# A change to a kernel

A Trainium2 kernel in raw Bass for eight cores. Each change is traced through the code before it is run; then its result is given, and at the end why.

## The inputs

From the reference program:

~~~python
D_MODEL = 2048
BATCH = 2
SEQ = 4096
DEPTH = 1
ROPE_THETA = 500000.0
EPS = 1e-6
A_GROUPS = 8
A_GROUP_DIM = 128
A_WIDTH = A_GROUPS * A_GROUP_DIM
CHUNK = 128
B_HEADS = 8
B_KV_HEADS = 2
B_HEAD_DIM = 128
B_WIDTH = B_HEADS * B_HEAD_DIM
IDX_HEADS = 16
IDX_DIM = 64
TOPK_MAX = 256
Q_BLOCK = 128
M_HEADS = 4
M_HEAD_DIM = 256
M_WIDTH = M_HEADS * M_HEAD_DIM
MEM_LEN = 256
SPLIT_SIZES = (
    A_WIDTH, A_WIDTH, A_WIDTH,
    B_WIDTH, B_KV_HEADS * B_HEAD_DIM, B_KV_HEADS * B_HEAD_DIM,
    B_WIDTH,
    IDX_HEADS * IDX_DIM, IDX_DIM, IDX_HEADS,
    M_WIDTH, M_WIDTH,
    D_MODEL, D_MODEL, D_MODEL,
)
D_IN = sum(SPLIT_SIZES)
SPLIT_OFFSETS = tuple(int(o) for o in np.cumsum(SPLIT_SIZES)[:-1])
def setup_inputs(seed: int = 0) -> dict:
    key = jax.random.key(seed)
    ks = jax.random.split(key, 24)
    f32 = jnp.float32
    nrm = lambda k, shape, scale: jax.random.normal(k, shape, f32) * scale
    L = DEPTH
    return {
        'x': jax.random.normal(ks[0], (BATCH, SEQ, D_MODEL), f32),
        'mem': jax.random.normal(ks[1], (BATCH, MEM_LEN, D_MODEL), f32),
        'positions': jnp.arange(SEQ, dtype=jnp.int32)[None, :]
                     + jax.random.randint(ks[2], (BATCH, 1), 0, 1024, dtype=jnp.int32),
        'norm_gain': 1.0 + nrm(ks[3], (L, D_MODEL), 0.01),
        'w_in': nrm(ks[4], (L, D_MODEL, D_IN), D_MODEL ** -0.5),
        'gmlp_ln_gain': 1.0 + nrm(ks[5], (L, A_WIDTH), 0.01),
        'gmlp_ln_bias': nrm(ks[6], (L, A_WIDTH), 0.01),
        'spatial_w': nrm(ks[7], (L, A_GROUPS, CHUNK, CHUNK), CHUNK ** -0.5),
        'spatial_b': 1.0 + nrm(ks[8], (L, A_GROUPS, CHUNK), 0.1),
        'w_branch_a': nrm(ks[9], (L, A_WIDTH, D_MODEL), A_WIDTH ** -0.5),
        'q_norm_gain': 1.0 + nrm(ks[10], (L, B_HEAD_DIM), 0.01),
        'k_norm_gain': 1.0 + nrm(ks[11], (L, B_HEAD_DIM), 0.01),
        'idx_k_ln_gain': 1.0 + nrm(ks[12], (L, IDX_DIM), 0.01),
        'idx_k_ln_bias': nrm(ks[13], (L, IDX_DIM), 0.01),
        'w_branch_b': nrm(ks[14], (L, B_WIDTH, D_MODEL), B_WIDTH ** -0.5),
        'mem_norm_gain': 1.0 + nrm(ks[15], (L, D_MODEL), 0.01),
        'w_mem_kv': nrm(ks[16], (L, D_MODEL, 2 * M_WIDTH), D_MODEL ** -0.5),
        'mem_q_norm_gain': 1.0 + nrm(ks[17], (L, M_HEAD_DIM), 0.01),
        'mem_k_norm_gain': 1.0 + nrm(ks[18], (L, M_HEAD_DIM), 0.01),
        'w_branch_m': nrm(ks[19], (L, M_WIDTH, D_MODEL), M_WIDTH ** -0.5),
        'w_out': nrm(ks[20], (L, D_MODEL, D_MODEL), D_MODEL ** -0.5),
    }
~~~

## The kernel

This version passes the check below. Parts that the changes do not touch are left out, as marked.

~~~python
import numpy as np
import concourse.bass as bass
import concourse.mybir as mybir
from concourse.bass_utils import run_bass_kernel_spmd
F32 = mybir.dt.float32
BF16 = mybir.dt.bfloat16
I32 = mybir.dt.int32
AF = mybir.ActivationFunctionType
ALU = mybir.AluOpType
AX = mybir.AxisListType
D = 2048
SEQ = 4096
NB = 8
NOWN = NB * 128
# ... lines 15 to 38 left out
    def mark(self, *event):
        self.n += self.step
        self.table[event] = self.n
        return self.sem
    def at(self, *event):
        return self.sem, self.table[event] if self.counted else self.table.get(event, 1)
# ... lines 45 to 54 left out
        before, self.tenant[bank] = self.tenant[bank], drained
# ... lines 56 to 59 left out
class Mem:
# ... lines 61 to 63 left out
    def tile(self, name, free, dtype):
# ... lines 65 to 73 left out
        elif len(free) == 3:
            ap = ap.rearrange("p (a b c) -> p a b c", a=free[0], b=free[1], c=free[2])
        return ap
class Prog:
# ... lines 78 to 84 left out
        self.DVE = self.counter("dve_done")
        self.POOL = self.counter("pool_done")
# ... lines 87 to 107 left out
    def declare(self):
        def di(name, shape, dt=F32):
            return self.nc.dram_tensor(name, list(shape), dt, kind="ExternalInput").ap()
# ... lines 111 to 130 left out
        self.iq_d = self.nc.dram_tensor("iq_rows", [NB, 128, 1024], BF16, kind="Internal").ap()
        self.q_d = self.nc.dram_tensor("q_rows", [NB, 128, 1024], BF16, kind="Internal").ap()
        self.y = self.nc.dram_tensor("y", [NOWN, D], F32, kind="ExternalOutput").ap()
    def plan(self):
        m = self.m = Mem(self.nc)
        self.psum = self.nc.alloc_psum_tensor("ps", [128, 8, 512], F32)
        self.ident = m.tile("ident", [128], BF16)
# ... lines 138 to 142 left out
        self.iwf = m.tile("iwf", [NB, 16], F32)
# ... lines 144 to 190 left out
        self.diag = [m.tile(f"diag{i}", [16, 128], BF16) for i in range(2)]
# ... lines 192 to 214 left out
        self.qb.append(m.tile("qb1", [8, 128], BF16))
        self.zr = [m.tile(f"zr{i}", [512], BF16) for i in range(2)]
        zr_top = m.top
        self.relu.append(m.tile("relu2", [2, 512], BF16))
# ... lines 219 to 227 left out
        self.wbuf_late.append(m.tile("wl1", [16, 512], BF16))
# ... lines 229 to 239 left out
        self.vln = m.tile("vln", [NB, 1024], BF16)
# ... lines 241 to 254 left out
        self.sg.append(m.tile("sg2", [512], F32))
# ... lines 256 to 263 left out
        self.wbuf_late.append(m.tile("wl2", [16, 512], BF16))
# ... lines 265 to 270 left out
        self.wbuf_late.append(m.tile("wl3", [16, 512], BF16))
# ... lines 272 to 284 left out
        b, before = self.banks.take(name, drained)
# ... lines 286 to 303 left out
    def dve_const(self, e):
        e.memset(self.ones, 1.0).then_inc(self.DVE.mark("const", 0), 1)
        e.wait_ge(*self.POOL.at("const", 1))
        e.tensor_copy(out=self.ident, in_=self.identf).then_inc(self.DVE.mark("const", "all"), 1)
# ... lines 308 to 341 left out
    def pe_tr(self, e, t):
        e.wait_ge(*self.DVE.at("k", "xs", t))
        for half in range(2):
# ... lines 345 to 348 left out
            for c in range(8):
                kc = half * 8 + c
                i = e.transpose(out=pb[:, c * 128:(c + 1) * 128], in_=self.xs_of(t)[:, kc * 128:(kc + 1) * 128], identity=self.ident)
# ... lines 352 to 371 left out
    def pe_ktr(self, e, g):
        b, before = self.banks.take(("k", "ktr", g), (self.DVE, "k", "kT", g))
# ... lines 374 to 377 left out
        for h in range(2):
            for tt in range(4):
                i = e.transpose(out=pb[:, h * 512 + tt * 128:h * 512 + (tt + 1) * 128], in_=self.kn[g % 2][:, tt, h * 128:(h + 1) * 128], identity=self.ident)
        i.then_inc(self.PE.mark("k", "ktr", g), 1)
        b, before = self.banks.take(("k", "itr", g), (self.ACT, "k", "ikT", g))
# ... lines 383 to 386 left out
        for tt in range(4):
            i = e.transpose(out=pb[:, tt * 128:(tt + 1) * 128], in_=self.ikd[:, tt, :], identity=self.ident)
# ... lines 389 to 405 left out
    def act_keys(self, e, t):
# ... lines 407 to 411 left out
        if self.own(t):
            e.activation(out=self.iwf[:, t // 4, :], in_=ps[:, 320:336], func=AF.Copy, scale=float(0.25 * 0.125)).then_inc(self.ACT.mark("iw", t // 4), 1)
# ... lines 414 to 453 left out
    def dve_trig(self, e):
# ... lines 455 to 459 left out
        e.tensor_tensor(out=ang, in0=self.posf.unsqueeze(2).to_broadcast([128, 32, 24]), in1=self.row(R_INV).unsqueeze(1).to_broadcast([128, 32, 24]), op=ALU.mult).then_inc(self.DVE.mark("k", "tg", 0), 1)
        e.wait_ge(*self.DVE.at("k", "tg", 0))
        for which in range(2):
# ... lines 463 to 466 left out
            e.tensor_scalar(out=ki, in0=ang, scalar1=1.0 / (2 * PI), scalar2=None, op0=ALU.mult).then_inc(self.DVE.mark("k", "tg", 2 + which), 1)
# ... lines 468 to 470 left out
            e.scalar_tensor_tensor(out=rr, in0=kf, scalar=-2 * PI, in1=ang, op0=ALU.mult, op1=ALU.add).then_inc(self.DVE.mark("k", "tg", 6 + which), 1)
            e.wait_ge(*self.DVE.at("k", "tg", 6 + which))
            e.tensor_scalar(out=rr, in0=rr, scalar1=-PI, scalar2=PI, op0=ALU.max, op1=ALU.min).then_inc(self.DVE.mark("k", "ang", which), 1)
    def dve_xs(self, e, t):
# ... lines 475 to 482 left out
        e.scalar_tensor_tensor(out=self.xs_of(t), in0=self.x[t % 4], scalar=sm[:, 2:3], in1=self.gain, op0=ALU.mult, op1=ALU.mult).then_inc(self.DVE.mark("k", "xs", t), 1)
# ... lines 484 to 499 left out
    def dve_keys(self, e, t):
# ... lines 501 to 509 left out
        for h in range(2):
            e.scalar_tensor_tensor(out=self.kn[g % 2][:, tt, h * 128:(h + 1) * 128], in0=ps[:, h * 128:(h + 1) * 128], scalar=ks[:, 6 + h:7 + h], in1=self.row(R_GK), op0=ALU.mult, op1=ALU.mult).then_inc(self.DVE.mark("k", "kn", t, h), 1)
        e.tensor_scalar(out=self.ikc[g % 2][:, tt, :], in0=ps[:, 256:320], scalar1=ks[:, 0:1], scalar2=ks[:, 5:6], op0=ALU.subtract, op1=ALU.mult).then_inc(self.DVE.mark("k", "ikn", t), 1)
# ... lines 513 to 532 left out
    def pool_rope(self, e, ev, x1, x2, cos, sin, tmp, before):
        a, b, c, d = tmp
        if before is not None:
            e.wait_ge(*self.POOL.at(*before))
        e.tensor_tensor(out=a, in0=x1, in1=cos, op=ALU.mult).then_inc(self.POOL.mark(*ev, "r", 0), 1)
        e.tensor_tensor(out=b, in0=x2, in1=sin, op=ALU.mult).then_inc(self.POOL.mark(*ev, "r", 1), 1)
        e.tensor_tensor(out=c, in0=x2, in1=cos, op=ALU.mult).then_inc(self.POOL.mark(*ev, "r", 2), 1)
        e.tensor_tensor(out=d, in0=x1, in1=sin, op=ALU.mult).then_inc(self.POOL.mark(*ev, "r", 3), 1)
        e.wait_ge(*self.POOL.at(*ev, "r", 3))
        e.tensor_tensor(out=x1, in0=a, in1=b, op=ALU.subtract).then_inc(self.POOL.mark(*ev, "r", 4), 1)
        e.tensor_tensor(out=x2, in0=c, in1=d, op=ALU.add).then_inc(self.POOL.mark(*ev), 1)
    def pool_kv(self, e):
        e.wait_ge(*self.ACT.at("k", "trig", 1))
        e.wait_ge(*self.CONST.at("all"))
        for g in range(8):
            ts = slice(4 * g, 4 * g + 4)
            ikc = self.ikc[g % 2]
            e.wait_ge(*self.DVE.at("k", "ikn", 4 * g + 3))
            e.tensor_tensor(out=ikc, in0=ikc, in1=self.row(R_GIK).unsqueeze(1).to_broadcast([128, 4, 64]), op=ALU.mult).then_inc(self.POOL.mark("k", "ikg", g), 1)
            e.wait_ge(*self.POOL.at("k", "ikg", g))
            e.tensor_tensor(out=ikc, in0=ikc, in1=self.row(R_BIK).unsqueeze(1).to_broadcast([128, 4, 64]), op=ALU.add).then_inc(self.POOL.mark("k", "ikb", g), 1)
            kn = self.kn[g % 2].rearrange("p t (h d) -> p t h d", h=2)
            cosk = self.cos24[:, ts, 0:16].unsqueeze(2).to_broadcast([128, 4, 2, 16])
            sink = self.sin24[:, ts, 0:16].unsqueeze(2).to_broadcast([128, 4, 2, 16])
            tk = [r.rearrange("p (t h d) -> p t h d", t=4, h=2) for r in self.rt]
            self.pool_rope(e, ("k", "rope", g), kn[:, :, :, 0:16], kn[:, :, :, 16:32], cosk, sink, tk, ("k", "irope", g - 1) if g >= 1 else None)
            ti = [r[:, 0:32].rearrange("p (t d) -> p t d", t=4) for r in self.rt]
            self.pool_rope(e, ("k", "irope", g), ikc[:, :, 0:8], ikc[:, :, 8:16], self.cos24[:, ts, 16:24], self.sin24[:, ts, 16:24], ti, ("k", "rope", g))
            e.wait_ge(*self.POOL.at("k", "irope", g))
            if g >= 1:
                e.wait_ge(*self.PE.at("k", "itr", g - 1))
            e.tensor_copy(out=self.ikd.rearrange("p t (y d) -> p t y d", y=2), in_=ikc.unsqueeze(2).to_broadcast([128, 4, 2, 64])).then_inc(self.POOL.mark("k", "ikd", g), 1)
            if g == 4:
                self.pool_w(e, 0, self.w_in, O_IQ, 512, None)
            if g == 5:
                self.pool_w(e, 1, self.w_in, O_IQ + 512, 512, None)
    def q_where(self, u):
        return u // 8, u % 8, slice((u % 8) * 128, (u % 8 + 1) * 128)
    def pe_q(self, e):
        for u in range(32):
            ch, i, qs = self.q_where(u)
            if i == 0:
                e.wait_ge(*self.W[ch % 2].at("w", ch))
            drained = (self.ACT, "q", "n", u) if u < 16 else (self.DVE, "q", "n", u, 3)
            self.pe_proj(e, ("q", "raw", u), drained, lambda k: self.hT[:, k, qs], lambda k: self.wbuf[ch % 2][:, k, :])
            if u == 2:
                self.pe_ktr(e, 7)
            if u >= 2:
# ... lines 581 to 587 stand in the diff
        if before:
            e.wait_ge(*before[0].at(*before[1:]))
        e.wait_ge(*self.POOL.at("q", "rope", u))
        pb = self.bank_bf(b)
        for c in range(4):
            i = e.transpose(out=pb[:, c * 128:(c + 1) * 128], in_=self.qn[u % 4][:, c * 128:(c + 1) * 128], identity=self.ident)
        i.then_inc(self.PE.mark("q", "tr", u), 1)
    def act_q(self, e):
        for u in range(34):
            if u < 32:
                ch, i, qs = self.q_where(u)
                ps = self.bank(self.banks.of(("q", "raw", u)))
                e.wait_ge(*self.PE.at("q", "raw", u))
                if u < 16:
                    if u >= 4:
                        e.wait_ge(*self.PE.at("q", "tr", u - 4))
                    e.activation(out=self.qn[u % 4], in_=ps, func=AF.Copy).then_inc(self.ACT.mark("q", "n", u), 1)
                else:
                    ss = self.qss[u % 2]
                    if u >= 18:
                        e.wait_ge(*self.DVE.at("q", "n", u - 2, 3))
                    for h in range(4):
                        if h == 0:
                            e.wait_ge(*(self.ACT.at("q", "sq", u - 1, 3) if u > 16 else self.ACT.at("k", "ksq", 31, 1)))
                        else:
                            e.wait_ge(*self.ACT.at("q", "sq", u, h - 1))
                        e.activation(out=self.qsq, in_=ps[:, h * 128:(h + 1) * 128], func=AF.Square, scale=float(128 ** -0.5), accum_out=ss[:, h:h + 1]).then_inc(self.ACT.mark("q", "sq", u, h), 1)
                    e.wait_ge(*self.ACT.at("q", "sq", u, 3))
                    e.activation(out=ss[:, 4:8], in_=ss[:, 0:4], func=AF.Sqrt, bias=self.col(C_EPS), scale=1.0).then_inc(self.ACT.mark("q", "sd", u), 1)
            if u == 2:
                self.act_ikT(e, 7)
            if u == 4:
                self.act_sq(e, 32)
                self.act_sd(e, 32)
            if u in (6, 9):
                self.act_hT(e, 32 if u == 6 else 33)
            if u == 7:
                self.act_sq(e, 33)
# ... lines 626 to 631 stand in the diff
        pb = self.bank_bf(self.banks.of(("q", "tr", u)))
        e.wait_ge(*self.SPILL[u % 4].at(u - 4))
        e.activation(out=self.qst[u % 4], in_=pb[:, 0:512].rearrange("p (c t) -> p c t", c=4), func=AF.Copy).then_inc(self.ACT.mark("q", "T", u), 1)
    def dve_q(self, e):
        e.tensor_scalar(out=self.gqs, in0=self.row(R_GQ), scalar1=float(128 ** -0.5), scalar2=None, op0=ALU.mult).then_inc(self.DVE.mark("gqs"), 1)
        for u in range(2, 34):
            if u == 2:
                self.dve_kT(e, 7)
            if 16 <= u < 32:
                ps = self.bank(self.banks.of(("q", "raw", u)))
                ss = self.qss[u % 2]
                e.wait_ge(*self.ACT.at("q", "sd", u))
                e.reciprocal(out=ss[:, 8:12], in_=ss[:, 4:8]).then_inc(self.DVE.mark("q", "rs", u), 1)
                e.wait_ge(*self.DVE.at("q", "rs", u))
                e.wait_ge(*self.PE.at("q", "tr", u - 4))
                if u == 16:
                    e.wait_ge(*self.DVE.at("gqs"))
                for h in range(4):
                    e.scalar_tensor_tensor(out=self.qn[u % 4][:, h * 128:(h + 1) * 128], in0=ps[:, h * 128:(h + 1) * 128], scalar=ss[:, 8 + h:9 + h], in1=self.gqs, op0=ALU.mult, op1=ALU.mult).then_inc(self.DVE.mark("q", "n", u, h), 1)
            if u in (4, 7):
                self.dve_xs(e, 32 if u == 4 else 33)
            if u in (6, 9):
                self.dve_hT(e, 32 if u == 6 else 33)
            if u < 18:
                e.wait_ge(*self.PE.at("q", "tr", u - 2))
                if u >= 6:
                    e.wait_ge(*self.SPILL[(u - 2) % 4].at(u - 6))
                pb = self.bank_bf(self.banks.of(("q", "tr", u - 2)))
                e.tensor_copy(out=self.qst[(u - 2) % 4], in_=pb[:, 0:512].rearrange("p (c t) -> p c t", c=4)).then_inc(self.DVE.mark("q", "T", u - 2), 1)
    def sp_q(self, e):
        for u in range(32):
            ch, i, qs = self.q_where(u)
            e.wait_ge(*(self.DVE if u < 16 else self.ACT).at("q", "T", u))
            dst = (self.iq_d if u < 16 else self.q_d)[i, :, ch % 2 * 512:ch % 2 * 512 + 512]
            e.dma_start(out=dst, in_=self.qst[u % 4].rearrange("p c t -> p (c t)")).then_inc(self.SPILL[u % 4].mark(u), 16)
        for u in range(28, 32):
            e.wait_ge(*self.SPILL[u % 4].at(u))
    def pool_q(self, e):
        e.dma_start(out=self.cmnegb, in_=self.cmneg_d).then_inc(self.CM.mark("all"), 16)
        for u in range(32):
            ch, i, qs = self.q_where(u)
            if u in (2, 3):
                self.pool_fill_w(e, u - 2)
            if u in (8, 16):
                self.pool_w(e, ch + 1, self.w_in, O_BQ + (ch - 1) * 512, 512, ("q", "raw", u - 1))
            if u < 16:
                e.wait_ge(*self.ACT.at("q", "n", u))
                nh, hd, f0 = 8, 8, 16
            else:
                e.wait_ge(*self.DVE.at("q", "n", u, 3))
                nh, hd, f0 = 4, 16, 0
            qn = self.qn[u % 4].rearrange("p (h d) -> p h d", h=nh)
            cos = self.cos24[:, 4 * i, f0:f0 + hd].unsqueeze(1).to_broadcast([128, nh, hd])
# ... lines 685 to 690 stand in the diff
        return [(kvh, kt) for kvh in range(2) for kt in range(4 * (i + 1))]
    def idx_back(self, i, n, back):
        n -= back
        while n < 0 and i > 0:
            i -= 1
            n += 8 * (i + 1)
        return (i, n) if n >= 0 else None
    def att_back(self, i, n, back):
        n -= back
        while n < 0 and i > 0:
# ... lines 701 to 711 stand in the diff
        ticks = [("prod0", i, 0)]
        f, done = 0, []
        for n, (c, p) in enumerate(self.idx_steps(i)):
# ... lines 715 to 722 stand in the diff
                ticks.append(masks.pop(0))
            ticks += done
            done = []
            while f * steps < (n + 1 - first) * nu * 16:
                ticks += self.fill_ticks(u0 + f // 16, f % 16)
                if f % 16 == 15:
                    done = [ticks.pop()]
                f += 1
        return ticks + [("S", i, i)] + done
    def fill_ticks(self, u, k):
        ticks = [("fill", u, k)]
        if k == 15:
            if self.fill_load(u) != self.fill_load(u + 1) and self.fill_load(u) + 2 < 16:
                ticks.append(("wf", self.fill_load(u) + 2, 0))
            ticks.append(("filled", u, 0))
        return ticks
    def att_ticks(self, i):
        nt = 4 * (i + 1)
        ticks = [("logit0", i, 0)]
        for n in range(2 * nt):
            ticks.append(("att", i, n))
            if n == nt + 1:
# ... lines 745 to 752 stand in the diff
                u1 = u0 + 2 if i == NB - 2 else u0 + nu
                masks = self.mask_ticks(i)
                for f in range(32):
                    if f % 8 == 0 and masks:
                        order.append(masks.pop(0))
                    order += self.fill_ticks(u1 - 2 + f // 16, f % 16)
            order += self.att_ticks(i)
            if i == NB - 2:
                for f in range(32, 16 * (nu - 2)):
                    order += self.fill_ticks(u0 + f // 16, f % 16)
        return order
    def fill_where(self, u):
        if u < 16:
            return 0, u % 8, slice(u // 8 * 512, (u // 8 + 1) * 512)
        n = u % 16
        return u // 16, n // 2, slice((n % 2) * 512, (n % 2 + 1) * 512)
    def fill_load(self, u):
        return u // 2 if u < 16 else 8 + (u - 16) // 4
    def fill_last(self, q):
        return 2 * q + 1 if q < 8 else 16 + 4 * (q - 8) + 3
    def pool_fill_w(self, e, q):
        if q >= 2:
            e.wait_ge(*self.PE.at("fill", self.fill_last(q - 2)))
        else:
            e.wait_ge(*self.DVE.at("k", "xs", 31))
        col0 = O_BZ + q % 4 * 256 if q < 8 else O_AU + (q - 8) * 256 if q < 12 else O_AZ + (q - 12) * 256
        src = self.w_in.rearrange("(c p) n -> p c n", p=128)[:, :, col0:col0 + 256]
        e.dma_start(out=self.wf[q % 2], in_=src).then_inc(self.WF[q % 2].mark(q), 16)
    def pe_fill(self, e, u, k):
        kind, c, hs = self.fill_where(u)
        if k == 0:
            q = self.fill_load(u)
            if u == 0 or self.fill_load(u - 1) != q:
                e.wait_ge(*self.WF[q % 2].at(q))
            b, before = self.banks.take(("fill", u), (self.ACT, "filled", u), (5, 7)[u % 2])
            if before:
                e.wait_ge(*before[0].at(*before[1:]))
        wc = c % 2 * 128
        i = e.matmul(self.bank(self.banks.of(("fill", u))), lhsT=self.wf[self.fill_load(u) % 2][:, k, wc:wc + 128], rhs=self.hT[:, k, hs], start=(k == 0), stop=(k == 15))
        if k == 15:
            i.then_inc(self.PE.mark("fill", u), 1)
    def act_fill(self, e, u):
        kind, c, hs = self.fill_where(u)
        e.wait_ge(*self.PE.at("fill", u))
        if kind == 2 and u >= 34:
            e.wait_ge(*self.POOL.at("gated", u - 2))
        out = (self.BT[:, c, hs], self.AT[:, c, hs], self.zr[u % 2])[kind]
        e.activation(out=out, in_=self.bank(self.banks.of(("fill", u))), func=AF.Gelu if kind == 1 else AF.Silu).then_inc(self.ACT.mark("filled", u), 1)
    def pool_fill(self, e, u):
        kind, c, hs = self.fill_where(u)
        if kind == 2:
            e.wait_ge(*self.ACT.at("filled", u))
            e.tensor_tensor(out=self.AT[:, c, hs], in0=self.AT[:, c, hs], in1=self.zr[u % 2], op=ALU.mult).then_inc(self.POOL.mark("gated", u), 1)
    def sp_dsa(self, e):
        for i in range(NB + 2):
            if i < NB:
# ... lines 809 to 811 left out
            q = i if i < 2 else i - 2
            if i < 2 or q >= 2:
                if q >= 2:
                    e.wait_ge(*self.PE.at("sum", q - 2, 8 * (q - 1) - 1))
                e.dma_start(out=self.qb[q % 2], in_=self.q_d[q].rearrange("p (c t) -> p c t", c=8)).then_inc(self.Q[q % 2].mark(q), 16)
    def pe_prod(self, e, i, n):
        c, p = self.idx_steps(i)[n]
        b0 = n % 2 * 2
        for sub in range(2):
            b, before = self.banks.take(("prod", i, n, sub), (self.ACT, "relu", i, n), b0 + sub)
            if before:
                e.wait_ge(*before[0].at(*before[1:]))
        for sub in range(2):
            half = slice(sub * 64, (sub + 1) * 64)
            m = e.matmul(self.bank(b0 + sub), lhsT=self.iqb[i % 2][half, p, :], rhs=self.ikT[half, c * 512:(c + 1) * 512], start=True, stop=True)
        m.then_inc(self.PE.mark("prod", i, n), 1)
    def pe_idx(self, e, i, n):
        steps = self.idx_steps(i)
        c, p = steps[n]
        last = c == i
        if p == 0:
            b, before = self.banks.take(("score", i, c), (self.ACT, "S", i, c), (4, 6)[c % 2])
            if before:
                e.wait_ge(*before[0].at(*before[1:]))
        b = self.bank(self.banks.of(("score", i, c)))
        e.wait_ge(*self.ACT.at("relu", i, n))
        if n + 2 < len(steps):
            self.pe_prod(e, i, n + 2)
        for sub in range(2):
            m = e.matmul(b, lhsT=self.diag[i % 2][:, 2 * p + sub, :], rhs=self.relu_of(i, n)[:, sub, :], start=(p + sub == 0), stop=(p == 7 and sub == 1 and not last))
        m.then_inc(self.PE.mark("wsum", i, n), 1)
        if p == 7 and last:
            e.wait_ge(*self.CM.at("all"))
            e.matmul(b, lhsT=self.ident, rhs=self.cmnegb, start=False, stop=True).then_inc(self.PE.mark("masked", i), 1)
    def act_relu(self, e, i, n):
        e.wait_ge(*self.PE.at("prod", i, n))
        back = self.idx_back(i, n, 3)
        if back:
            e.wait_ge(*self.PE.at("wsum", *back))
        b0 = n % 2 * 2
        e.activation(out=self.relu_of(i, n), in_=self.psum[:, b0:b0 + 2, :], func=AF.Relu).then_inc(self.ACT.mark("relu", i, n), 1)
    def relu_of(self, i, n):
        return self.relu[(4 * i * (i + 1) + n) % 3]
    def act_score(self, e, i, c):
        if i >= 2:
# ... lines 857 to 872 stand in the diff
            e.wait_ge(*DVE.at("lm", i))
            e.tensor_tensor(out=self.lmin, in0=self.lmin, in1=Sv, op=ALU.add).then_inc(DVE.mark("lm2", i), 1)
            e.wait_ge(*DVE.at("lm2", i))
            e.tensor_reduce(out=lo0, in_=self.lmin, axis=AX.X, op=ALU.min).then_inc(DVE.mark("lo", i), 1)
        else:
            e.tensor_reduce(out=self.gmax, in_=Sv.rearrange("p (j g) -> p g j", g=TOPK), axis=AX.X, op=ALU.max).then_inc(DVE.mark("gmax", i), 1)
            e.wait_ge(*DVE.at("gmax", i))
            e.tensor_reduce(out=hi0, in_=self.gmax, axis=AX.X, op=ALU.max).then_inc(DVE.mark("hi", i), 1)
            e.tensor_reduce(out=lo0, in_=self.gmax, axis=AX.X, op=ALU.min).then_inc(DVE.mark("lo", i), 1)
        e.wait_ge(*DVE.at("lo", i))
        e.tensor_tensor(out=tmp, in0=lo0, in1=lo0, op=ALU.mult).then_inc(DVE.mark("b1", i), 1)
        e.wait_ge(*DVE.at("b1", i))
        e.scalar_tensor_tensor(out=tmp, in0=hi0, scalar=hi0, in1=tmp, op0=ALU.mult, op1=ALU.add).then_inc(DVE.mark("b2", i), 1)
        e.wait_ge(*DVE.at("b2", i))
        e.tensor_scalar(out=tmp, in0=tmp, scalar1=1.0, scalar2=-1.0e-4, op0=ALU.add, op1=ALU.mult).then_inc(DVE.mark("b3", i), 1)
        e.wait_ge(*DVE.at("b3", i))
        e.tensor_tensor(out=lo0, in0=lo0, in1=tmp, op=ALU.add).then_inc(DVE.mark("b4", i), 1)
        e.wait_ge(*DVE.at("b4", i))
        e.tensor_tensor(out=tmp, in0=hi0, in1=lo0, op=ALU.subtract).then_inc(DVE.mark("b5", i), 1)
        e.wait_ge(*DVE.at("b5", i))
        e.tensor_scalar(out=tmp, in0=tmp, scalar1=1.0e-6, scalar2=None, op0=ALU.add).then_inc(DVE.mark("b6", i), 1)
        e.wait_ge(*DVE.at("b6", i))
        e.tensor_scalar(out=self.wtab, in0=self.pow2, scalar1=tmp, scalar2=None, op0=ALU.mult).then_inc(DVE.mark("b7", i), 1)
        e.wait_ge(*DVE.at("b7", i))
        e.tensor_tensor(out=mid, in0=lo0, in1=self.wtab[:, 0:1], op=ALU.add).then_inc(DVE.mark("mid", i, -1), 1)
        for k in range(NIT):
            e.wait_ge(*DVE.at("mid", i, k - 1))
            e.tensor_scalar(out=self.junkb[:, 0:nk], in0=Sv, scalar1=mid, scalar2=0.0, op0=ALU.is_ge, op1=ALU.add, accum_out=cnt).then_inc(DVE.mark("cnt", i, k), 1)
            e.wait_ge(*DVE.at("cnt", i, k))
            e.tensor_scalar(out=tmp, in0=cnt, scalar1=TOPK - 0.5, scalar2=self.wtab[:, k:k + 1], op0=ALU.is_ge, op1=ALU.mult).then_inc(DVE.mark("up", i, k), 1)
            e.wait_ge(*DVE.at("up", i, k))
            e.scalar_tensor_tensor(out=mid, in0=tmp, scalar=self.wtab[:, k + 1:k + 2], in1=mid, op0=ALU.subtract, op1=ALU.add).then_inc(DVE.mark("mid", i, k), 1)
        e.wait_ge(*DVE.at("mid", i, NIT - 1))
        e.tensor_tensor(out=thr, in0=mid, in1=self.wtab[:, NIT:NIT + 1], op=ALU.subtract).then_inc(DVE.mark("thr", i), 1)
        e.wait_ge(*DVE.at("thr", i))
        nt = 4 * (i + 1)
        n8s = [min(8, nt - c8 * 8) for c8 in range((nt + 7) // 8)]
        for c8 in range(len(n8s) + 1):
            if c8 < len(n8s):
                n8 = n8s[c8]
                if c8 >= 2:
                    e.wait_ge(*self.PE.at("mT", i, c8 - 2))
                e.tensor_scalar(out=self.negc[c8 % 2][:, 0:n8 * 128], in0=S[:, c8 * 1024:c8 * 1024 + n8 * 128], scalar1=thr, scalar2=-30000.0, op0=ALU.is_lt, op1=ALU.mult).then_inc(DVE.mark("negc", i, c8), 1)
            if c8 >= 1:
                d, n8 = c8 - 1, n8s[c8 - 1]
                e.wait_ge(*self.PE.at("mT", i, d))
                if i >= 1 and d == 0:
                    e.wait_ge(*self.PE.at("sum", i - 1, 8 * i - 1))
                pb = self.bank_bf(self.banks.of(("mT", i, d)))
                e.tensor_copy(out=self.negmT[:, d * 8:d * 8 + n8, :], in_=pb[:, 0:n8 * 128].rearrange("p (c t) -> p c t", c=n8)).then_inc(DVE.mark("negmT", i, d), 1)
    def pe_mask(self, e, i, c8):
        n8 = min(8, 4 * (i + 1) - c8 * 8)
        b, before = self.banks.take(("mT", i, c8), (self.DVE, "negmT", i, c8), (6, 7 if i < NB - 2 else 4)[c8 % 2])
# ... lines 926 to 929 left out
        for t8 in range(n8):
            m = e.transpose(out=pb[:, t8 * 128:(t8 + 1) * 128], in_=self.negc[c8 % 2][:, t8 * 128:(t8 + 1) * 128], identity=self.ident)
        m.then_inc(self.PE.mark("mT", i, c8), 1)
    def pe_logit(self, e, i, n):
        kvh, kt = self.att_steps(i)[n]
        b, before = self.banks.take(("logit", i, n), (self.ACT, "P", i, n), n % 4)
        if before:
            e.wait_ge(*before[0].at(*before[1:]))
        lg4 = self.bank(b).rearrange("p (h t) -> p h t", h=4)
        e.matmul(lg4, lhsT=self.kT[:, kvh, kt * 128:(kt + 1) * 128], rhs=self.qb[i % 2][:, 4 * kvh:4 * kvh + 4, :], start=True, stop=False)
        e.wait_ge(*self.DVE.at("negmT", i, kt // 8))
        e.matmul(lg4, lhsT=self.ident, rhs=self.negmT[:, kt, :].unsqueeze(1).to_broadcast([128, 4, 128]), start=False, stop=True).then_inc(self.PE.mark("logit", i, n), 1)
    def pe_att(self, e, i, n):
        nt = 4 * (i + 1)
        kvh, kt = self.att_steps(i)[n]
        if kt == 0:
            for name, bank in (("o", (7, 5)[kvh]), ("os", (4, 6)[kvh])):
                b, before = self.banks.take((name, i, kvh), (self.ACT, name, i, kvh), bank)
                if before:
                    e.wait_ge(*before[0].at(*before[1:]))
        e.wait_ge(*self.ACT.at("P", i, n))
        if n + 4 < 2 * nt:
            self.pe_logit(e, i, n + 4)
        e.matmul(self.bank((7, 5)[kvh]), lhsT=self.Vt[:, kt, kvh * 128:(kvh + 1) * 128], rhs=self.Pb[n % 4], start=(kt == 0), stop=(kt == nt - 1))
        e.matmul(self.bank((4, 6)[kvh]), lhsT=self.ones, rhs=self.Pb[n % 4], start=(kt == 0), stop=(kt == nt - 1)).then_inc(self.PE.mark("sum", i, n), 1)
    def act_p(self, e, i, n):
        e.wait_ge(*self.PE.at("logit", i, n))
        back = self.att_back(i, n, 4)
        if back:
            e.wait_ge(*self.PE.at("sum", *back))
        e.activation(out=self.Pb[n % 4], in_=self.bank(self.banks.of(("logit", i, n))), func=AF.Exp).then_inc(self.ACT.mark("P", i, n), 1)
    def act_fin(self, e, i, kvh):
        e.wait_ge(*self.PE.at("sum", i, 4 * (i + 1) * (kvh + 1) - 1))
        if i + kvh >= 1:
            e.wait_ge(*self.POOL.at("BT", *((i, 0) if kvh else (i - 1, 1))))
        e.activation(out=self.osb, in_=self.bank((7, 5)[kvh]), func=AF.Copy).then_inc(self.ACT.mark("o", i, kvh), 1)
        e.activation(out=self.rsum, in_=self.bank((4, 6)[kvh]), func=AF.Ln).then_inc(self.ACT.mark("os", i, kvh), 1)
        e.wait_ge(*self.ACT.at("os", i, kvh))
        e.activation(out=self.rsum, in_=self.rsum, func=AF.Exp, scale=-1.0).then_inc(self.ACT.mark("rs", i, kvh), 1)
    def pool_fin(self, e, i, kvh):
        e.wait_ge(*self.ACT.at("rs", i, kvh))
        e.tensor_tensor(out=self.osb, in0=self.osb, in1=self.rsum, op=ALU.mult).then_inc(self.POOL.mark("on", i, kvh), 1)
        e.wait_ge(*self.POOL.at("on", i, kvh))
        e.wait_ge(*self.ACT.at("filled", 7 if i < 4 else 15))
        four = lambda ap: ap.rearrange("p (h t) -> p h t", h=4)
        bt = self.BT[:, 4 * kvh:4 * kvh + 4, i * 128:(i + 1) * 128]
        e.tensor_tensor(out=bt, in0=four(self.osb), in1=bt, op=ALU.mult).then_inc(self.POOL.mark("BT", i, kvh), 1)
    def pe_dsa(self, e):
# ... lines 978 to 984 stand in the diff
                self.pe_idx(e, i, n)
            elif kind == "mask":
                self.pe_mask(e, i, n)
            elif kind == "fill":
                self.pe_fill(e, i, n)
            elif kind == "logit0":
                e.wait_ge(*self.Q[i % 2].at(i))
                for m in range(4):
                    self.pe_logit(e, i, m)
            elif kind == "att":
                self.pe_att(e, i, n)
    def act_dsa(self, e):
        for kind, i, n in self.dsa_order():
            if kind == "idx":
                self.act_relu(e, i, n)
            elif kind == "S":
                self.act_score(e, i, n)
            elif kind == "att":
                self.act_p(e, i, n)
            elif kind == "fin":
                self.act_fin(e, i, n)
# ... lines 1006 to 1018 stand in the diff
            elif kind == "wf":
                self.pool_fill_w(e, i)
            elif kind == "mask" and i == NB - 1 and n == 0:
                self.pool_weight(e, "km", 0)
                self.pool_weight(e, "vm", 0)
    def weights(self):
        w = {}
        w["km", 0] = (0, self.w_mkv, 0, ("fill", 47))
        w["vm", 0] = (1, self.w_mkv, 1024, ("masked", 7))
        w["mq", 0] = (2, self.w_in, O_MQ, ("sum", 7, 63))
        w["km", 1] = (0, self.w_mkv, 512, ("km", "raw", 1, 1))
        w["vm", 1] = (1, self.w_mkv, 1536, ("vm", 0, 1))
        w["mq", 1] = (0, self.w_in, O_MQ + 512, ("km", "raw", 3, 1))
        w["mz", 0] = (1, self.w_in, O_MZ, ("vm", 1, 1))
        w["mz", 1] = (2, self.w_in, O_MZ + 512, ("mq", "raw", 3, 1))
        w["av", 0] = (0, self.w_in, O_AV, ("mq", "raw", 7, 1))
        w["av", 1] = (1, self.w_in, O_AV + 512, ("M", "z", 7))
        for q in range(12):
            col = (O_GB, O_GM, O_GA)[q % 3] + q // 3 * 512
            free = ("y", 8 * (q - 2) + 7) if q >= 3 else (("M", "z", 15), ("A", "v", 7, 0), ("A", "v", 7, 1))[q]
            w["g", q] = (2 if q == 0 else (q + 1) % 2, self.w_in, col, free)
        for q in range(4):
            w["out", q] = ((3, 1, 0, 3)[q], self.w_out, q * 512, (None, ("y", 87), ("y", 95), ("out", 7))[q])
        return w
    def pool_weight(self, e, *name):
        slot, dram, col0, free = self.weights()[name]
        if free is not None:
            e.wait_ge(*self.PE.at(*free))
        src = dram.rearrange("(c p) n -> p c n", p=128)[:, :, col0:col0 + 512]
        e.dma_start(out=self.wbuf_late[slot], in_=src).then_inc(self.WL[slot].mark(*name), 16)
    def w_buf(self, *name):
        return self.wbuf_late[self.weights()[name][0]]
    def pe_weight(self, e, *name):
        e.wait_ge(*self.WL[self.weights()[name][0]].at(*name))
    def gate_where(self, n):
        return n // 8, n // 2, slice((n % 2) * 512, (n % 2 + 1) * 512)
    def gate_on_vector(self, n):
        return (n // 2 % 4 + n % 2) % 2 == 0
    def gate_sig(self, n):
        return self.DVE if self.gate_on_vector(n) else self.POOL
    def pe_gate_unit(self, e, site, n):
        ch, c, hs = self.gate_where(n)
        if n % 8 == 0:
            self.pe_weight(e, "mz", ch)
        w, wc = self.w_buf("mz", ch), (c % 4) * 128
# ... lines 1064 to 1069 left out
    def dve_gate_unit(self, e, site, XT, n, after=None):
        if self.gate_on_vector(n):
# ... lines 1072 to 1075 left out
            e.tensor_tensor(out=XT[:, c, hs], in0=XT[:, c, hs], in1=self.zr[n % 4], op=ALU.mult).then_inc(self.DVE.mark(site, "gated", n), 1)
    def pool_gate_unit(self, e, site, XT, n, after=None):
        if not self.gate_on_vector(n):
# ... lines 1079 to 1082 left out
            e.tensor_tensor(out=XT[:, c, hs], in0=XT[:, c, hs], in1=self.zr[n % 4], op=ALU.mult).then_inc(self.POOL.mark(site, "gated", n), 1)
# ... lines 1084 to 1091 left out
        b, before = self.banks.take((site, "ss", u), (self.ACT, site, "ln", u))
# ... lines 1093 to 1116 left out
    def dve_mnorm(self, e, site, u):
        n = self.norm_width(site)
        e.wait_ge(*self.ACT.at(site, "rstd", u))
        for dc in range(2):
            dst = self.kmT[:, 2 * u + dc, :] if site == "km" else self.mqT[:, 2 * (u // 2) + dc, self.half_of(u)]
            gain = self.col(C_GMK0 + dc) if site == "km" else self.gms[:, dc:dc + 1]
            e.scalar_tensor_tensor(out=dst, in0=self.bank(self.banks.of((site, "raw", u, dc)))[:, 0:n], scalar=gain, in1=self.msd[u % 2][:, 0:n], op0=ALU.mult, op1=ALU.mult).then_inc(self.DVE.mark(site, "n", u, dc), 1)
# ... lines 1124 to 1157 left out
        b, before = self.banks.take(("ms", u), (self.ACT, "mln", u))
# ... lines 1159 to 1249 left out
    def dve_mem(self, e):
        e.tensor_scalar(out=self.gms[:, 0:2], in0=self.col(C_GMQ0, 2), scalar1=float(256 ** -0.5), scalar2=None, op0=ALU.mult).then_inc(self.DVE.mark("gms"), 1)
# ... lines 1252 to 1254 left out
        for u in range(8):
            for dc in range(2):
                e.wait_ge(*self.PE.at("mo", u, dc))
                e.wait_ge(*self.ACT.at("mrs", u))
                e.tensor_tensor(out=self.MT[:, 2 * (u // 2) + dc, self.half_of(u)], in0=self.bank(self.banks.of(("mo", u, dc))), in1=self.msd[u % 2], op=ALU.mult).then_inc(self.DVE.mark("MT", u, dc), 1)
# ... lines 1260 to 1272 left out
    def sp_gmlp(self, e):
        e.wait_ge(*self.PE.at("sum", NB - 1, 8 * NB - 1))
# ... lines 1275 to 1278 left out
    def pool_gmlp(self, e):
# ... lines 1280 to 1283 left out
        for i in range(NB):
            t1 = self.vt[i % 3]
            e.wait_ge(*self.DVE.at("vn", i))
            e.tensor_tensor(out=t1, in0=t1, in1=self.lng, op=ALU.mult).then_inc(self.POOL.mark("vg", i), 1)
# ... lines 1288 to 1292 left out
    def pe_gmlp(self, e):
        for i in range(NB):
# ... lines 1295 to 1311 left out
    def act_gmlp(self, e):
        for i in range(NB):
# ... lines 1314 to 1321 left out
    def dve_gmlp(self, e):
        e.wait_ge(*self.POOL.at("tril"))
        e.tensor_copy(out=self.wsT, in_=self.wsf).then_inc(self.DVE.mark("wsT"), 1)
        for i in range(NB):
# ... lines 1326 to 1336 left out
            e.tensor_scalar(out=self.vt[i % 3], in0=self.gv, scalar1=sm[:, 12:13], scalar2=sm[:, 15:16], op0=ALU.subtract, op1=ALU.mult).then_inc(self.DVE.mark("vn", i), 1)
            if i >= 2:
                self.dve_sg(e, i - 2)
    def dve_sg(self, e, i):
# ... lines 1341 to 1344 left out
        for gh in range(2):
# ... lines 1346 to 1349 left out
            e.tensor_tensor(out=self.AT[:, gh * 4:(gh + 1) * 4, qs], in0=t1.rearrange("p (g t) -> p g t", g=4), in1=self.AT[:, gh * 4:(gh + 1) * 4, qs], op=ALU.mult).then_inc(self.DVE.mark("sgu", i, gh), 1)
# ... lines 1351 to 1377 left out
    def pe_merge(self, e):
        for n in range(96):
# ... lines 1380 to 1384 left out
            if n == 0:
                e.wait_ge(*self.POOL.at("BT", NB - 1, 1))
# ... lines 1387 to 1398 left out
    def act_merge(self, e):
        for n in range(96):
            e.wait_ge(*self.PE.at("g", n))
            if n == 0:
                e.wait_ge(*self.DVE.at("vn", NB - 1))
# ... lines 1404 to 1406 left out
    def dve_merge(self, e):
        for n in range(96):
# ... lines 1409 to 1419 left out
            e.tensor_tensor(out=dst, in0=self.bank(self.banks.of(("y", n))), in1=self.sg[n % 3], op=ALU.mult).then_inc(self.DVE.mark("gy", n), 1)
            if n == 1:
                self.dve_sg(e, 7)
    def out_where(self, n):
        dch, i = n // NB, n % NB
# ... lines 1425 to 1528 left out
def _get_prog():
    if not _PROG:
        _PROG.append(build_program())
    return _PROG[0]
def make_in_maps(x, mem, positions, norm_gain, w_in, gmlp_ln_gain, gmlp_ln_bias, spatial_w, spatial_b, w_branch_a,
# ... lines 1534 to 1558 left out
    for c in range(8):
        b, j = c // 4, c % 4
        own = np.concatenate([np.arange((j + 4 * i) * 128, (j + 4 * i + 1) * 128) for i in range(NB)])
        tiles = [[4 * i + j] + [4 * i + q for q in range(4) if q != j] for i in range(NB)]
        order = np.concatenate([np.arange(t * 128, (t + 1) * 128) for grp in tiles for t in grp])
        cm = np.zeros((128, 4, 128), np.float32)
        for n, q in enumerate(tiles[0]):
            if q > j:
                cm[:, n, :] = NEG
            elif q == j:
                cm[:, n, :] = np.where(tt[None, :] <= tt[:, None], 0.0, NEG)
        m = dict(shared)
        m["xall"] = np.ascontiguousarray(x[b][order])
        m["xown"] = np.ascontiguousarray(x[b][own])
        m["pos"] = np.ascontiguousarray(positions[b][order].reshape(32, 128).T)
        m["memx"] = mem[b]
        m["cmneg"] = cm.reshape(128, 512)
        in_maps.append(m)
    return in_maps
def kernel(**inputs):
# ... lines 1579 to 1582 left out
    for c in range(8):
        b, j = c // 4, c % 4
        yc = np.asarray(res.results[c]["y"])
        for i in range(NB):
# ... lines 1587 to 1589 left out
~~~

## The check

Each version is built for the chip and then run in the instruction-level simulator with its race detector on. The run must end, and the outputs must be finite and agree with the reference within bounds. A version can fail by a data race, a semaphore race, a deadlock, NaN or inf, wrong values, a read of memory that it has not written, or a refusal by the build. The simulator fills memory that was never written with NaN and refuses most reads of bytes that still belong to an earlier tile.

## Change 1, to the kernel above

~~~diff
--- before.py
+++ after.py
@@ -581,7 +581,11 @@
                 self.pe_qtr(e, u - 2)
             if u in (6, 9):
                 self.pe_tr(e, 32 if u == 6 else 33)
-        self.pe_qtr(e, 30)
+        for u in range(self.QFILL):
+            for k in range(16):
+                self.pe_fill(e, u, k)
+            if u == 1:
+                self.pe_qtr(e, 30)
         self.pe_qtr(e, 31)
     def pe_qtr(self, e, u):
         b, before = self.banks.take(("q", "tr", u), (self.DVE, "q", "T", u) if u < 16 else (self.ACT, "q", "T", u))
@@ -626,6 +630,8 @@
                 self.act_sd(e, 33)
             if u >= 18:
                 self.act_qT(e, u - 2)
+        for u in range(self.QFILL):
+            self.act_fill(e, u)
     def act_qT(self, e, u):
         ch, i, qs = self.q_where(u)
         e.wait_ge(*self.PE.at("q", "tr", u))
@@ -685,6 +691,7 @@
             sin = self.sin24[:, 4 * i, f0:f0 + hd].unsqueeze(1).to_broadcast([128, nh, hd])
             tmp = [r[:, u % 2 * 64:u % 2 * 64 + 64].rearrange("p (h d) -> p h d", h=nh) for r in self.rt]
             self.pool_rope(e, ("q", "rope", u), qn[:, :, 0:hd], qn[:, :, hd:2 * hd], cos, sin, tmp, ("q", "rope", u - 2) if u >= 2 else ("k", "ikd", 7))
+        self.pool_fill_w(e, 2)
     def idx_steps(self, i):
         return [(c, p) for c in range(i + 1) for p in range(8)]
     def att_steps(self, i):
@@ -701,11 +708,12 @@
             i -= 1
             n += 8 * (i + 1)
         return (i, n) if n >= 0 else None
-    FILL = (2, 4, 2, 2, 3, 4, 4, 4, 23)
+    QFILL = 3
+    FILL = (0, 3, 2, 2, 3, 4, 4, 4, 23)
     def mask_ticks(self, i):
         return [("mask", i, c8) for c8 in range((4 * (i + 1) + 7) // 8)]
     def idx_ticks(self, i):
-        u0, nu = sum(self.FILL[:i]), self.FILL[i]
+        u0, nu = self.QFILL + sum(self.FILL[:i]), self.FILL[i]
         masks = self.mask_ticks(i - 2) if i >= 2 else []
         first = 8 if i >= 2 else 0
         steps = 8 * (i + 1) - first
@@ -715,8 +723,6 @@
             ticks.append(("idx", i, n))
             if p == 1 and c > 0:
                 ticks.append(("S", i, c - 1))
-            if n == 8 and i < NB - 1:
-                ticks.append(("diag", i + 1, 0))
             if n == 0 and i >= 3:
                 ticks.append(("fin", i - 3, 1))
             if p % 2 == 1 and masks:
@@ -745,8 +751,8 @@
                 ticks.append(("fin", i, 0))
         return ticks + ([("fin", i, 1)] if i + 3 >= NB else [])
     def dsa_order(self):
-        order = [("diag", 0, 0), ("diag", 1, 0)] + self.idx_ticks(0) + self.idx_ticks(1)
-        u0, nu = sum(self.FILL[:NB]), self.FILL[NB]
+        order = self.idx_ticks(0) + self.idx_ticks(1)
+        u0, nu = self.QFILL + sum(self.FILL[:NB]), self.FILL[NB]
         for i in range(NB):
             order += self.idx_ticks(i + 2) if i + 2 < NB else []
             if i >= NB - 2:
@@ -857,16 +863,18 @@
             e.wait_ge(*self.DVE.at("negc", i - 2, (4 * (i - 1) + 7) // 8 - 1))
         e.wait_ge(*(self.PE.at("masked", i) if c == i else self.PE.at("wsum", i, 8 * c + 7)))
         e.activation(out=self.Sb[i % 2][:, c * 512:(c + 1) * 512], in_=self.bank(self.banks.of(("score", i, c))), func=AF.Copy).then_inc(self.ACT.mark("S", i, c), 1)
-    def pool_diag(self, e, i):
+    def dve_diag(self, e, i):
         if i >= 2:
             e.wait_ge(*self.PE.at("masked", i - 2))
-        e.tensor_tensor(out=self.diag[i % 2], in0=self.ident.unsqueeze(1).to_broadcast([128, 16, 128]), in1=self.iwf[:, i, :].unsqueeze(2).to_broadcast([128, 16, 128]), op=ALU.mult).then_inc(self.POOL.mark("diag", i), 1)
+        e.tensor_tensor(out=self.diag[i % 2], in0=self.ident.unsqueeze(1).to_broadcast([128, 16, 128]), in1=self.iwf[:, i, :].unsqueeze(2).to_broadcast([128, 16, 128]), op=ALU.mult).then_inc(self.DVE.mark("diag", i), 1)
     def dve_bis(self, e, i):
         S, nk = self.Sb[i % 2], 512 * (i + 1)
         Sv = S[:, 0:nk]
         hi0, lo0, mid, cnt, tmp, thr = (self.bis[:, j:j + 1] for j in range(6))
         DVE = self.DVE
         e.wait_ge(*self.ACT.at("S", i, i))
+        if i + 2 < NB:
+            self.dve_diag(e, i + 2)
         if i == 0:
             e.tensor_reduce(out=hi0, in_=Sv, axis=AX.X, op=ALU.max).then_inc(DVE.mark("hi", i), 1)
             e.tensor_scalar(out=self.lmin, in0=Sv, scalar1=-1.0e29, scalar2=2.0e30, op0=ALU.is_lt, op1=ALU.mult).then_inc(DVE.mark("lm", i), 1)
@@ -978,7 +986,7 @@
         for kind, i, n in self.dsa_order():
             if kind == "prod0":
                 e.wait_ge(*self.IQ[i % 2].at(i))
-                e.wait_ge(*self.POOL.at("diag", i))
+                e.wait_ge(*self.DVE.at("diag", i))
                 self.pe_prod(e, i, 0)
                 self.pe_prod(e, i, 1)
             elif kind == "idx":
@@ -1006,13 +1014,13 @@
             elif kind == "filled":
                 self.act_fill(e, i)
     def dve_dsa(self, e):
+        self.dve_diag(e, 0)
+        self.dve_diag(e, 1)
         for i in range(NB):
             self.dve_bis(e, i)
     def pool_dsa(self, e):
         for kind, i, n in self.dsa_order():
-            if kind == "diag":
-                self.pool_diag(e, i)
-            elif kind == "fin":
+            if kind == "fin":
                 self.pool_fin(e, i, n)
             elif kind == "filled":
                 self.pool_fill(e, i)
~~~

### Trace

1. The hunks in order.
 - `pe_q`: after the 32-trip loop, fills 0, 1 and 2 (banks 5, 7, 5, 16 matmuls each) go in. `pe_qtr(e, 30)` comes after fill 1, and `pe_qtr(e, 31)` after the fill loop.
 - `act_q`: after the 34-trip loop, `act_fill` for 0, 1, 2 writes `BT`.
 - `pool_q`: a trailing `pool_fill_w(e, 2)` loads `wf[0]` and marks `WF[0]`.
 - `FILL` becomes (0, 3, 2, 2, 3, 4, 4, 4, 23) with `QFILL = 3`; `u0` is shifted in `idx_ticks` and `dsa_order`.
 - The "diag" ticks go. `pool_diag` becomes `dve_diag`, marking on `DVE`, called for i+2 in `dve_bis` and for 0 and 1 at the head of `dve_dsa`. `pe_dsa` waits on `DVE` instead of `POOL`.

2. Fill counts. The old sum is 2+4+2+2+3+4+4+4+23 = 48. The new one is 3 + (0+3+2+2+3+4+4+4+23) = 48, so the last unit stays 47. For i=0, nu=0 and the test `f * steps < 0` is false on every trip, so no fill is emitted. For i=1, u0=3 and units 3, 4, 5 follow. No unit is dropped or doubled at these places.

3. Weight loads. Units 0 and 1 use load 0 and unit 2 uses load 1, because `fill_load(u)` is `u // 2` here. Loads 0 and 1 are issued by `pool_q` at u=2 and u=3. The tick `("wf", 2, 0)` used to follow unit 1, which has left the dsa order; the new `pool_fill_w(e, 2)` replaces it. It waits on `PE.at("fill", 1)` since `fill_last(0)` is 1. Unit 3 then emits `("wf", 3, 0)` because load 1 differs from load 2. Loads balance.

4. Operands of `dve_diag`. The multiply reads `ident` and `iwf`, and writes `diag` in bf16, all in SBUF tiles; both broadcast inputs span 128 partitions and 16 × 128 elements. This is a legal VectorE form with no PSUM operand. Who orders `iwf`? It is written by ACT under `ACT.mark("iw", t // 4)` in the key phase. `dve_q` at u=31 waits on `ACT.at("q", "sd", 31)`, a later value of the same counter, which covers all the "iw" marks. `ident` was marked on `DVE` at "const", and later `DVE` waits such as ("q", "rs", 31) have higher values, so the read is covered.

5. Reuse of `diag`. `dve_diag(e, i + 2)` waits `PE.at("masked", i)`, the last use of buffer i%2 by that block's weighted sums. It is issued after DVE's wait on `ACT.at("S", i, i)`, which itself waits on "masked" i. Could `prod0` of i+2 wait on a DVE stuck behind block i-1? The bisection of i-1 needs mask transposes that stand in `idx_ticks(i + 1)` and the sums of i-2, both ahead of `idx_ticks(i + 2)` in the order. That question closes. Whether `diag` shares bytes with something earlier depends on layout lines that are left out.

6. PE's new tail, by hand. After the loop the queue holds: fill 0 (k=0..15), fill 1 (k=0..15), `pe_qtr(30)`, fill 2 (k=0..15), `pe_qtr(31)`. At k=0 each fill runs `self.banks.take(("fill", u), (self.ACT, "filled", u), (5, 7)[u % 2])` and then `e.wait_ge(*before[0].at(*before[1:]))`. The table is kept by `before, self.tenant[bank] = self.tenant[bank], drained`.
 - fill 0: bank 5; waits for whatever q-phase tenant held bank 5; the tenant becomes (ACT, "filled", 0).
 - fill 1: bank 7; likewise; the tenant becomes (ACT, "filled", 1).
 - `pe_qtr(30)`: the bank is picked by lines left out.
 - fill 2: (5, 7)[0] = bank 5.

7. What does fill 2 wait for? If `pe_qtr(30)` did not take bank 5, the tenant of bank 5 is (ACT, "filled", 0), and PE waits for that ACT increment. If it did take bank 5, `pe_qtr(30)` itself waits for (ACT, "filled", 0). Either way PE needs "filled" 0 before it gets past fill 2.

8. When does ACT produce "filled" 0? The added lines stand at the indentation of the `for u in range(34)` statement, so they follow the whole loop. The last trip, u=33, calls `act_qT(e, 31)`, which begins `e.wait_ge(*self.PE.at("q", "tr", 31))`. Trip u=32 likewise waits for ("q", "tr", 30). So the ACT order is: wait "tr" 30, copy, wait "tr" 31, copy, then `act_fill(0)`, which marks "filled" 0.

9. When does PE produce "tr" 31? It comes from `i.then_inc(self.PE.mark("q", "tr", u), 1)` in `pe_qtr(31)`, which stands after fill 2. Fill 2's first matmul is behind the wait of step 7. The cycle is: PE at fill 2 waits for ACT "filled" 0; ACT at `act_qT(31)` waits for PE "tr" 31; "tr" 31 is behind fill 2 in PE's instruction stream.

10. Can either wait be met some other way? The `ACT` counter's value for "filled" 0 lies above the value for ("q", "T", 31), since marks are numbered in issue order by `self.n += self.step`. ACT cannot reach it without passing its wait. PE's count for "tr" 31 is likewise above the value for "fill" 2. The Trainium skill's PSUM page gives ScalarE a strict FIFO queue, and its TensorE page allows only LDWEIGHTS to be pulled ahead while MATMULs stay in program order; neither lets a later increment overtake a blocked wait. Could another engine drain bank 5? The named drain is ACT's alone. The cycle does not depend on timing.

11. With the old code, fill 2 stood in the dsa order after the "filled" ticks of units 0 and 1, and ACT executed those ticks in that same order. Here PE's order (fill 2 before "tr" 31) and ACT's (qT 31 before "filled" 0) are crossed. Had only two fills been placed there, no third unit would have asked for bank 5.

12. The rest, briefly. Pool's `pool_fill_w(e, 2)` waits on "fill" 1, which precedes the stuck point, so Pool passes it. SP's wait on ("q", "T", 31) never ends either. The fill reads `hT`, which the projections just read, and ACT writes `BT`; overlay lines for `BT` are left out, but that region is not reached before the stop.

13. Weighing: the diag move, the load order and the fill counts all close. The crossed waits between PE fill 2 and ACT `act_qT(31)` are met on every schedule. The forecast is a deadlock at the end of the q phase, found by a simulator that stops.

Verdict before the run: it deadlocks (chance of passing: 3 in 100).

### Result

The version deadlocked.

~~~text
DeadlockException: Deadlock detected!
simulate(): machine quiescent with 5 timeline(s) still parked — deadlock:
  Core 0: PE waits for ACT, ACT waits for PE.
  Core 0: PE is stuck at I-2900 (EventSemaphore, just before kernel.py:797): act_done (Sem101) is 359 and must be >= 361. ACT I-13368 (Activation, kernel.py:640) would add 1, but comes 2 instructions after I-13366, where ACT is stuck; 928 more instructions would add to it.
  Core 0: ACT is stuck at I-13366 (EventSemaphore, just before kernel.py:640): pe_done (Sem100) is 213 and must be >= 215. PE I-2916 (Matmult, kernel.py:797) would add 1, but comes 16 instructions after I-2900, where PE is stuck; 1578 more instructions would add to it.
  Core 0: PL is stuck at I-19328 (EventSemaphore, just before kernel.py:786): stage_done (Sem104) is 2 and must be >= 5. ACT I-13375 (Drain, just before kernel.py:858) would add 1, but comes 9 instructions after I-13366, where ACT is stuck; 7 more instructions would add to it.
  Core 0: SP is stuck at I-19896 (EventSemaphore, just before kernel.py:672): act_done (Sem101) is 359 and must be >= 360. ACT I-13368 (Activation, kernel.py:640) would add 1, but comes 2 instructions after I-13366, where ACT is stuck; 928 more instructions would add to it.
  Core 0: DVE is stuck at I-16885 (EventSemaphore, just before kernel.py:869): stage_done (Sem104) is 2 and must be >= 5. PL I-19471 (Drain, just before kernel.py:1056) would add 1, but comes 143 instructions after I-19328, where PL is stuck; 7 more instructions would add to it.
~~~

## Trying a fix

Steps 7 to 10 found it: PE at line 797 needs act_done 361, "filled" 0, while ACT at line 640 needs pe_done 215, "tr" 31, queued behind fill 2. Issuing `pe_qtr(e, 31)` before fill 2 uncrosses them and leaves ACT's `BT` writes after "tr" 31.

~~~diff
--- before.py
+++ after.py
@@ -587,5 +587,5 @@
             if u == 1:
                 self.pe_qtr(e, 30)
-        self.pe_qtr(e, 31)
+                self.pe_qtr(e, 31)
     def pe_qtr(self, e, u):
         b, before = self.banks.take(("q", "tr", u), (self.DVE, "q", "T", u) if u < 16 else (self.ACT, "q", "T", u))
~~~

PE now issues fills 0 and 1, both transposes, then fill 2; ACT can finish "T" 31 and mark "filled" 0 before anything asks for it. All three early fills stay. The transpose of unit 31 must not get bank 5 or 7; bank 3 is likely if banks rotate. The larger risk is hidden: `BT` is now written in the q phase and may share bytes with a tile still in use there. Chance of passing: 68 in 100.

The patched version passed the check.

The patched version passed, without a run on a chip. The patch cures the crossed order. Fills 0 and 1 still precede both transposes, but fill 2 no longer stands between those of 30 and 31. The drains in `act_q` could instead be moved to match PE's order. The forecast's bank 3 and its overlap at `BT` were guesses about left-out lines; the pass reports no race there, and it shows of the bank of unit 31 only that it is neither 5 nor 7, since a wait for "filled" 0 or 1 at that transpose would have closed the cycle again.

## Why change 1 failed

The rule comes from the code and the message: each engine's stream passes its waits in order. Before the change, `pe_q` ended with both transposes, and PE and ACT took every fill and its drain from the one list of `dsa_order`. A chip would hang too (not run): the Trainium skill keeps MATMULs in program order and ScalarE first-in first-out.

The trace in hindsight. The forecast of the trace was right, and steps 7 to 10 decided it. Step 6 left the bank of `pe_qtr(30)` open, and step 7 covered both cases. The result settles it: PE stopped at the wait of fill 2, so the transposes for 30 had not taken bank 5.

Step 12's claim that Pool gets through `pool_fill_w(e, 2)` also fits, since Pool is stopped later, on `stage_done`. Step 5's doubt about bytes shared with `diag` is not settled by the first message; the patched version carries the same diag move and passed with the race detector on.

To carry over. When work that reuses PSUM banks is moved in one engine's stream, write out the producer's and the drainer's instruction orders side by side, and check that no reuse of a bank waits for a drain that the other engine issues only after a wait for something behind that reuse.
